# A change to a kernel

A Trainium2 kernel in raw Bass. Each change is traced through the code before it is run; then its result is given, and at the end why.

## The inputs

From the reference program:

~~~python
D_MODEL = 1024
BATCH = 1
SEQ = 1024
DEPTH = 1
SB_HEADS = 8
SB_HEAD_DIM = 64
SB_WIDTH = SB_HEADS * SB_HEAD_DIM
MLA_HEADS = 4
MLA_NOPE_DIM = 128
MLA_ROPE_DIM = 64
MLA_QK_DIM = MLA_NOPE_DIM + MLA_ROPE_DIM
MLA_V_DIM = 128
MLA_Q_RANK = 384
MLA_KV_RANK = 256
MLA_WIDTH = MLA_HEADS * MLA_V_DIM
MIX_WIDTH = SB_WIDTH + MLA_WIDTH
IN_PROJ_WIDTH = 3 * SB_WIDTH + MLA_Q_RANK + MLA_KV_RANK + MLA_ROPE_DIM
D_FF = -(-8 * D_MODEL // (3 * 256)) * 256
N_MOD = 6
BLOCK_Q = 128
ROPE_THETA = 10000.0
EPS = 1e-6
kernel_name = "hymba_sb_mla_adaln_layer"
_drawn_inputs = setup_inputs
def setup_inputs(seed: int = 0) -> dict:
    key = jax.random.key(seed)
    ks = jax.random.split(key, 24)
    f32 = jnp.float32
    def w(k, shape, fan_in):
        return jax.random.normal(k, shape, f32) * (fan_in ** -0.5)
    def gain(k, n):
        return 1.0 + 0.01 * jax.random.normal(k, (DEPTH, n), f32)
    x = jax.random.normal(ks[0], (BATCH, SEQ, D_MODEL), f32)
    c = jax.random.normal(ks[1], (BATCH, D_MODEL), f32)
    offsets = jax.random.randint(ks[2], (BATCH, 1), 0, 512, dtype=jnp.int32)
    positions = offsets + jnp.arange(SEQ, dtype=jnp.int32)[None, :]
    return {
        "x": x,
        "c": c,
        "positions": positions,
        "w_ada": w(ks[3], (DEPTH, D_MODEL, N_MOD * D_MODEL), D_MODEL) * 0.5,
        "b_ada": 0.01 * jax.random.normal(ks[4], (DEPTH, N_MOD * D_MODEL), f32),
        "norm_attn": gain(ks[5], D_MODEL),
        "norm_ffn": gain(ks[6], D_MODEL),
        "w_in": w(ks[7], (DEPTH, D_MODEL, IN_PROJ_WIDTH), D_MODEL),
        "q_a_norm": gain(ks[8], MLA_Q_RANK),
        "w_q_up": w(ks[9], (DEPTH, MLA_Q_RANK, MLA_HEADS * MLA_QK_DIM), MLA_Q_RANK),
        "kv_a_norm": gain(ks[10], MLA_KV_RANK),
        "w_kv_up": w(ks[11], (DEPTH, MLA_KV_RANK, MLA_HEADS * (MLA_NOPE_DIM + MLA_V_DIM)), MLA_KV_RANK),
        "q_norm": gain(ks[12], MLA_QK_DIM),
        "k_nope_norm": gain(ks[13], MLA_NOPE_DIM),
        "k_rope_norm": gain(ks[14], MLA_ROPE_DIM),
        "out_norm_sb": gain(ks[15], SB_WIDTH),
        "out_norm_mla": gain(ks[16], MLA_WIDTH),
        "w_out": w(ks[17], (DEPTH, MIX_WIDTH, D_MODEL), MIX_WIDTH),
        "w_gate": w(ks[18], (DEPTH, D_MODEL, D_FF), D_MODEL),
        "w_up": w(ks[19], (DEPTH, D_MODEL, D_FF), D_MODEL),
        "w_down": w(ks[20], (DEPTH, D_FF, D_MODEL), D_FF),
    }
def setup_inputs(seed=0):
    import zlib
    import numpy as np
    out = dict(_drawn_inputs(seed))
    spreads = {}
    factors = {'b_ada': 3.931,
     'norm_attn': 8.0,
     'norm_ffn': 8.0,
     'q_a_norm': 8.0,
     'kv_a_norm': 8.0,
     'q_norm': 8.0,
     'k_nope_norm': 8.0,
     'k_rope_norm': 8.0,
     'out_norm_sb': 8.0,
     'out_norm_mla': 8.0}
    for name, (base, spread) in spreads.items():
        noise = np.random.default_rng([zlib.crc32(name.encode()), seed]).standard_normal(out[name].shape)
        drawn = base * np.exp(spread * noise) if base else spread * noise
        out[name] = __import__('jax').numpy.asarray(drawn.astype(out[name].dtype))
    for name, factor in factors.items():
        out[name] = (out[name] * factor).astype(out[name].dtype)
    return out
~~~

## The kernel

This version passes the check below. Parts that the changes do not touch are left out, as marked.

~~~python
import numpy as np
from contextlib import ExitStack
import concourse.bass as bass
from concourse import mybir
F32 = mybir.dt.float32
F32R = mybir.dt.float32r
BF16 = mybir.dt.bfloat16
I32 = mybir.dt.int32
ALU = mybir.AluOpType
ACT = mybir.ActivationFunctionType
AX = mybir.AxisListType
P = 128
S = 1024
# ... lines 14 to 16 left out
SBH, SBD = 8, 64
MH, NOPE, ROPE, VD = 4, 128, 64, 128
QK = NOPE + ROPE
# ... lines 20 to 31 left out
W_COLS = [1536, 1664, 1792, 1920, 2048, 2112] + [128 * t for t in range(8)]
N_T = len(W_COLS)
# ... lines 34 to 53 left out
        self.eng, self.sem, self.base, self.n, self.at = eng, sem, 0, 0, 0
# ... lines 55 to 62 left out
        self.at = self.base + i * per
# ... lines 64 to 66 left out
        self.at = self.base
ORDER0 = [7, 1, 5, 3, 2, 4, 0, 6]
ORDER1 = [1, 3, 0, 2, 4, 5, 6, 7]
# ... lines 70 to 75 stand in the diff
BLOCKS = [NT - i for _, i in UNITS]
G0 = [(b + 1) // 2 for b in BLOCKS]
# ... lines 78 to 86 stand in the diff
MLA_GROUPS = [(1, c) for c in range(4)] + [(0, c) for c in range(4)]
# ... lines 88 to 94 stand in the diff
        return nc.alloc_sbuf_tensor_at(name, shape, dt, offset=base + int(kb * 1024))
    ident = at("ident", [P, P], F32, 0)
# ... lines 97 to 128 left out
    WH = [at(f"WH{s}", [P, D], F32R, 10 + 8 * s) for s in range(2)]
    WL = [at(f"WL{s}", [P, D], F32R, 14 + 8 * s) for s in range(2)]
# ... lines 131 to 137 stand in the diff
    sqs = at("sqs", [P, S], F32, 194)
    x_in = at("x_in", [P, KD, S], F32, 106)
# ... lines 140 to 147 left out
    UQH = at("UQH", [P, 3, MH * QK], F32R, 106)
    UQL = at("UQL", [P, 3, MH * QK], F32R, 115)
    UKH = at("UKH", [P, 2, D], F32R, 124)
# ... lines 151 to 167 left out
    QN = at("QN", [P, MH, S], F32, 142)
    KN = at("KN", [P, MH, S], F32, 158)
    VM = at("VM", [P, NT, MH * VD], F32, 174)
    QRK = at("QRK", [P, 3, S], F32, 190)
    VS = at("VS", [P, NT, SBH * SBD], F32, 66)
# ... lines 173 to 178 left out
    mkH = [at(f"mkH{e}", [P, S], F32R, 114 + 16 * e) for e in range(2)]
    mkL = [at(f"mkL{e}", [P, S], F32R, 118 + 16 * e) for e in range(2)]
# ... lines 181 to 190 stand in the diff
    beta = [at(f"beta{s}", [P, S], F32, 142 + 4 * s) for s in range(2)]
    omb = [at(f"omb{s}", [P, S], F32, 150 + 4 * s) for s in range(2)]
    left = [at(f"left{s}", [P, S + 8], F32, 158 + 4.5 * s) for s in range(2)]
    wT = [at(f"wT{s}", [P, S], F32, 167 + 4 * s) for s in range(2)]
    o_sb = at("o_sb", [P, NT, SBH * SBD], F32, 190)
    mixH = [at(f"mixH{c}", [P, S], F32R, kb) for c, kb in enumerate((122, 126, 130, 134, 106, 110, 114, 118))]
    mixL = [at(f"mixL{c}", [P, S], F32R, kb) for c, kb in enumerate((82, 86, 90, 94, 98, 102, 182, 186))]
# ... lines 198 to 224 left out
    dWH = [at(f"dWH{s}", [P, D], F32R, kb) for s, kb in enumerate((122, 50))]
    dWL = [at(f"dWL{s}", [P, D], F32R, kb) for s, kb in enumerate((126, 54))]
    draw = [at(f"draw{s}", [P, D], F32, kb) for s, kb in enumerate((130, 58))]
    TH = [at(f"TH{s}", [P, 512], F32R, kb) for s, kb in enumerate((134, 62))]
    TL = [at(f"TL{s}", [P, 512], F32R, kb) for s, kb in enumerate((136, 64))]
    traw = [at(f"traw{s}", [P, 512], F32, kb) for s, kb in enumerate((138, 146))]
    xres = at("xres", [P, KD, 512], F32, 90)
    yst = at("yst", [P, KD, 512], F32, 106)
    ps = ctx.enter_context(nc.psum_tensor("ps", [P, 8, 512], F32))
    def pair(b, n=S):
# ... lines 235 to 244 stand in the diff
    sem = {n: ctx.enter_context(nc.semaphore(n)) for n in names}
    ada1_in = [ctx.enter_context(nc.semaphore(f"ada1_in{k}")) for k in range(KD // 2)]
    xin_in = [ctx.enter_context(nc.semaphore(f"xin_in{k}")) for k in range(4)]
    sraw_in = [ctx.enter_context(nc.semaphore(f"sraw_in{k}")) for k in range(2)]
# ... lines 249 to 254 stand in the diff
    def after(n):
        return n + 1 + PRIME
# ... lines 257 to 263 left out
    def stick_heads(tt):
        return o_sb[:, ORDER0.index(tt), :]
# ... lines 266 to 293 left out
    def _(sp):
        def load_raw(r, par, i, src):
            if not (isinstance(r, int) and r < 2):
                sp.wait_ge(sem["split_h"], r - 1)
                sp.wait_ge(sem["split_l"], r - 1)
            sp.dma_start(raw[par % 2][:, 0:src.shape[-1]], src).then_inc(raw_in[par % 2], 16)
        sp.dma_start(cols[:], cols_d).then_inc(sem["small_in"], 16)
        sp.dma_start(rows[:], rows_d).then_inc(sem["small_in"], 16)
        sp.dma_start(pos_i[:], pos_d).then_inc(sem["small_in"], 16)
        for k in range(4):
            sp.dma_start(x_in[:, 2 * k:2 * k + 2, :], xT[2 * k:2 * k + 2].rearrange("j p n -> p j n")).then_inc(xin_in[k], 16)
        for j in range(2):
            load_raw(j, j, 0, win_d[j])
        for g in range(KD // 2):
            sp.dma_start(ada1[:, g], ada1_d[g]).then_inc(ada1_in[g], 16)
        step = 0
# ... lines 310 to 318 stand in the diff
            repeat(sp, n, body)
            step += n
        for h in (N_T + 2, N_T + 3):
# ... lines 322 to 327 stand in the diff
                load_raw(r, r, 0, qup_d[k] if k < 3 else kvup_d[k - 3])
            else:
# ... lines 330 to 340 stand in the diff
        for p in range(1, SBH // 2):
            for e in range(2):
                sp.wait_ge(sem["s_qk"], after((p - 1) * NU + 8 * e + 7))
                stack_head(p, e)
        sp.dma_start(x2[:], xT.rearrange("j p n -> p j n")).then_inc(sem["x2_in"], 16)
        sp.wait_ge(sem["s_qk"], after((SBH // 2 - 1) * NU + 7))
        for u in range(2):
            load_raw(raw_index(H_OUT) + u, raw_index(H_OUT) + u, 0, wout_d[u])
        with sp.Fori(0, N_OUT // 2 - 1) as i:
            for u in range(2):
                r = raw_index(H_OUT) + 2 + u
                load_raw(r + 2 * i, r, i, one(wout_d[bass.ds(2 + u + 2 * i, 1)].rearrange("o p n -> p o n")))
        for u in range(2):
            r = raw_index(H_GU) + u
            load_raw(r, r, 0, gu_d[u])
        sp.wait_ge(sem["x2_half"], 4)
        sp.dma_start(x2_d.rearrange("j p n -> p j n"), x2[:]).then_inc(sem["x2_spill"], 16)
        for t in range(2, 2 * N_STD):
            r = raw_index(H_GU) + t
            load_raw(r, r, 0, gu_d[t])
        def load_pair(u):
            f = N_STD + u
            if u >= 2:
                sp.wait_ge(sem["g_l"], NQ * (u - 2) + Q_U2 + 1)
            sp.dma_start(sraw[u % 2][:].rearrange("p g k n -> p g (k n)"), gu_d[2 * f:2 * f + 2].rearrange("g p n -> p g n")).then_inc(sraw_in[u % 2], 16)
        def store_t(f):
            if f < N_STD:
                sp.wait_ge(sem["t_done"], f + 1 + PRIME)
                sp.dma_start(t_d[f], gs[f][:]).then_inc(t_out[f % 2], 16)
            else:
                sp.wait_ge(sem["g_t"], 2 * (f - N_STD) + 2)
                sp.dma_start(t_d[f], tst[f % 2][:]).then_inc(t_out[f % 2], 16)
        sp.wait_ge(sem["pe_tile"], after(H_OUT + N_OUT - 1))
        load_pair(0)
        store_t(0)
        sp.wait_ge(sem["x_l"], 3)
# ... lines 377 to 383 left out
        def load_down(d):
            hf, f = d // NF, d % NF
            if d == 0:
                sp.wait_ge(sem["g_l"], NQ * (NSU - 1))
            elif d == 1:
                sp.wait_ge(sem["g_mm"], NQ * (NSU - 1) + Q_S1 + 1)
            else:
                sp.wait_ge(sem["d_l"], d - 1)
            sp.dma_start(draw[d % 2][:], down_d[f]).then_inc(d_in[d % 2], 16)
            if d < 2:
                if d == 1:
                    sp.wait_ge(sem["g_mm"], NQ * (NSU - 1) + Q_G1 + 1)
            else:
                sp.wait_ge(sem["tl_done"], d - 1)
            if hf == 0:
                sp.wait_ge(t_out[f % 2], 16 * (f // 2 + 1))
            sp.dma_start(traw[d % 2][:], t_d[f, :, 512 * hf:512 * hf + 512]).then_inc(traw_in[d % 2], 16)
# ... lines 401 to 407 left out
    def _(pool):
# ... lines 409 to 427 left out
        def rsqrt(k, row, t0=0, t1=NT):
# ... lines 429 to 434 left out
        pool.wait_ge(sem["kr_ms"], 1)
        nc.gpsimd.tensor_tensor(kre[:], kms[:], nhalf[:, 0:NT], ALU.pow).then_inc(sem["kr_r"], 1)
# ... lines 437 to 450 left out
            pool.wait_ge(sem["q_ms"], m + 1)
            nc.gpsimd.tensor_tensor(rstd[:, s, 0:4], qms[:, s, 0:4], nhalf[:, 0:4], ALU.pow).then_inc(sem["q_r"], 1)
            pool.wait_ge(sem["k_ms"], m + 1)
            nc.gpsimd.tensor_tensor(rstd[:, s, 4:8], qms[:, s, 4:8], nhalf[:, 0:4], ALU.pow).then_inc(sem["rk_done"], 1)
            if m in (2, 6):
                pool.wait_ge(sem["rk_done"], after(m))
            if m == 2:
                pool.wait_ge(sem["kr_turn"], 1)
                rope_key_zero(KRH, 0)
            if m == 6:
                pool.wait_ge(sem["ll_done"], after(NT - 1))
                rope_key_zero(KRL, 0)
        pool.wait_ge(sem["rk_done"], after(NT - 1))
        pool.wait_ge(sem["tr_done"], after(NT - 1))
# ... lines 465 to 467 left out
            pool.wait_ge(sem["m_qk"], after(u))
            o = 64 * (1 - e)
            pool.memset(headKL[e][o:o + 64, :].bitcast(F32), 0.0).then_inc(sem["sk_zero"], 1)
            pool.wait_ge(sem["sk_zero"], e + 1)
# ... lines 472 to 484 left out
        for hf in range(2):
# ... lines 486 to 491 left out
            for o in range(KD):
                pool.wait_ge(sem["y_done"], hf * KD + o + 1)
                pool.dma_start(out_d[o, :, 512 * hf:512 * hf + 512], yst[:, o, :]).then_inc(sem["y_out"], 16)
            pool.wait_ge(sem["y_out"], 16 * KD * (hf + 1))
    @block.scalar
    def _(act):
        for n in ("in_evac", "lh_done", "q_sq", "k_sq", "kv_free", "k_scaled", "t_act", "m_exp", "m_ta", "s_nb", "s_b", "s_ta", "silu_done"):
            act.sem_inc(sem[n], PRIME)
        A = nc.scalar.activation
        def split(h, par, i):
# ... lines 502 to 504 left out
            A(WH[par % 2][:], raw[r % 2][:], ACT.Copy).then_inc(sem["split_h"], 1)
# ... lines 506 to 509 left out
        for j in range(KD):
            act.wait_ge(xin_in[j // 2], 16)
# ... lines 512 to 523 left out
        def in_tile(t, par, i, dst, last=False):
# ... lines 525 to 527 left out
            A(dst, pair(2 * (par % 2)), ACT.Copy).then_inc(sem["in_evac"], 1)
        def in_pair(t0, i):
            for u in range(2):
                t = t0 + 2 * i + u
                dst = one(lowT[:, bass.ds(t, 1), :]) if t0 < 6 else qkT[:, t - 6, :]
                in_tile(t, t0 + u, i, dst)
# ... lines 534 to 538 left out
        act.wait_ge(sem["kr_mm"], 1)
        A(krq[:], pair(4).rearrange("p (t n) -> p t n", t=NT)[:, :, ROPE:P], ACT.Square).then_inc(sem["kr_sq"], 1)
# ... lines 541 to 546 left out
        in_pair(8, 0)
        for k in range(3, 5):
            low_square(k)
        in_pair(10, 0)
        act.wait_ge(sem["kr_rot"], 1)
# ... lines 552 to 557 stand in the diff
        act.wait_ge(sem["low_done"], 5)
        value_out(0)
        value_out(2)
        def up_split(k):
            r = UP_RAW[k]
            act.wait_ge(raw_in[r % 2], 16 * (r // 2 + 1))
            dst, src = (UQH[:, k, :], raw[r % 2][:, 0:MH * QK]) if k < 3 else (UKH[:, k - 3, :], raw[r % 2][:])
            A(dst, src, ACT.Copy).then_inc(sem["split_h"], 1)
        act.wait_ge(sem["ada_acc"], KD + 1)
        for k in range(3):
            up_split(k)
            split(N_T + 5 + k, N_T + 5 + k, 0)
        act.wait_ge(sem["mod2_mm"], KD)
        up_split(3)
        def low_split(m):
            if m >= 2:
                act.wait_ge(sem["kv_mm"], after(m - 2))
            A(LH[m % 2][:], lowT[:, 0:5, token_tile(m)], ACT.Copy).then_inc(sem["lh_done"], 1)
# ... lines 576 to 580 left out
        def mla_split(what, p, e, t=slice(0, S)):
            if p:
                act.wait_ge(sem["m_qk"], after(NU * (p - 1) + (7 if e == 0 else NU - 1)))
            dst, src = {"r": (mrH[p], QRK[:, p, t]), "q": (mqH[e], QN[:, 2 * p + e, t]), "k": (mkH[e], KN[:, 2 * p + e, t])}[what]
            A(dst[:, t], src, ACT.Copy).then_inc(sem["m_h"], 1)
        def rope_key_high(e):
            o = slice(64 * e, 64 * e + 64)
            A(KRH[e][o, :], QRK[o, 2, :], ACT.Copy).then_inc(sem["kr_h"], 1)
        def turn_out(tt):
            act.wait_ge(sem["tr_done"], after(tt))
# ... lines 591 to 594 left out
            A(QN[:, :, token_tile(tt)], ps[:, 4, :].rearrange("p (h n) -> p h n", h=MH), ACT.Copy).then_inc(sem["t_act"], 1)
# ... lines 596 to 604 left out
        def turn_rope(tt):
            A(QRK[:, 0:2, token_tile(tt)], ps[:, 6, 0:2 * P].rearrange("p (h n) -> p h n", h=2), ACT.Copy).then_inc(sem["t_act"], 1)
        def up_tile(m, s):
            kv = ps[:, 2:4, :].rearrange("p b (h c n) -> p (b h) c n", h=2, c=2)
            act.wait_ge(sem["q_mm"], after(m))
            if m:
                act.wait_ge(sem["q_ms"], m)
            A(sqq[:].rearrange("p (b n) -> p b n", b=2), ps[:, 0:2, 0:384], ACT.Square).then_inc(sem["q_sq"], 1)
            if m >= 2:
                act.wait_ge(sem["tr_done"], after(m - 2))
            A(work[s][:, 0:MH * QK].rearrange("p (b n) -> p b n", b=2), ps[:, 0:2, 0:384], ACT.Copy).then_inc(sem["q_copied"], 1)
            if m < NT - 1:
                low_split(m + 1)
            act.wait_ge(sem["kv_mm"], after(m))
            if m:
                act.wait_ge(sem["k_ms"], m)
            A(ksq[:].rearrange("p (h n) -> p h n", h=MH), kv[:, :, 0, :], ACT.Square).then_inc(sem["k_sq"], 1)
            A(work[s][:, 768:1280].rearrange("p (h n) -> p h n", h=MH), kv[:, :, 0, :], ACT.Copy).then_inc(sem["kv_free"], 1)
            A(one3(VM[:, NT - 1 - m:NT - m, :]), kv[:, :, 1, :], ACT.Copy).then_inc(sem["kv_free"], 1)
            if m:
                turn_out(m - 1)
            else:
                act.wait_ge(sem["kr_turn"], 1)
                A(QRK[:, 2, :], pair(6), ACT.Copy).then_inc(sem["kr_out"], 1)
            act.wait_ge(sem["rk_done"], after(m))
            act.wait_ge(sem["kv_free"], 2 * m + 1 + PRIME)
            for h in range(MH):
                o = 768 + 128 * h
                A(work[s][:, o:o + P], work[s][:, o:o + P], ACT.Copy, scale=rstd[:, s, 4 + h:5 + h]).then_inc(sem["k_scaled"], 1)
            if m == 3:
                act.wait_ge(sem["kr_out"], 1)
# ... lines 636 to 640 left out
        for m in range(NT):
            up_tile(m, m % 2)
# ... lines 643 to 655 stand in the diff
            n = G0[v] * P
            A(pmT[v % 2][:, 0:n], ps[:, 4, 0:n], ACT.Copy).then_inc(sem["m_ta"], 1)
        def stick_copy(u):
            i, v = divmod(u, NU)
            act.wait_ge(sem["s_tr"], after(u))
# ... lines 661 to 674 stand in the diff
            A(o_mla[:, tt, :], o_mla[:, tt, :], ACT.Copy, scale=nrs[:, tt:tt + 1]).then_inc(sem["n_scaled"], 1)
        def mla_high(g):
            hf, c = MLA_GROUPS[g]
            act.wait_ge(sem["n_mm"], g + 1)
            A(mixH[4 + c][:, half(hf)], ps[:, MLA_BANK[g], :], ACT.Copy, scale=cols[:, C_ON + 4 + c:C_ON + 5 + c]).then_inc(sem["n_h"], 1)
        def stick_squares(k):
            tt = ORDER1[k]
            act.wait_ge(sem["s_o"], after(SINGLE0 + k))
# ... lines 683 to 687 left out
        def stick_high(g):
            hf, c = STICK_GROUPS[g]
            act.wait_ge(sem["o_mm"], g + 1)
            A(mixH[c][:, half(hf)], ps[:, STICK_BANK[c], :], ACT.Copy, scale=cols[:, C_ON + c:C_ON + c + 1]).then_inc(sem["mix_h"], 1)
        def mla_step(u):
# ... lines 693 to 696 left out
            A(pm[v % 2][:, 0:n], pair(2 * (v % 2), n), ACT.Exp, bias=nmx[:, v:v + 1],
# ... lines 698 to 704 left out
                act.wait_ge(sem["t_dve"], after(NT - 1))
                first_split(LATE)
# ... lines 707 to 713 stand in the diff
            n = stick_blocks(i, v) * P
            if last and SB_OUT <= v < SB_OUT + 2:
                split(H_OUT + v - SB_OUT, H_OUT + v - SB_OUT, 0)
            if i == SBH // 2 - 2 and v < NT:
# ... lines 718 to 724 left out
            if u == 0:
                act.wait_ge(sem["m_qk"], after(NM - 1))
            act.wait_ge(sem["s_qk"], after(u))
            act.wait_ge(sem["s_scan"], after(u - 2))
            A(omb[v % 2][:, 0:n], pair(2 * (v % 2), n), ACT.Sigmoid, scale=-(SBD ** -0.5)).then_inc(sem["s_nb"], 1)
            if u < 2:
                mla_copy(NM - 2 + u, NU - 2 + u)
            else:
                if u == 2:
                    act.wait_ge(sem["m_av"], after(NM - 1))
# ... lines 735 to 744 stand in the diff
                stick_squares(0)
            if last and v == NU - 1:
# ... lines 747 to 760 left out
        for tt in range(4):
            A(stick_heads(tt), stick_heads(tt), ACT.Copy, scale=ors[:, tt:tt + 1]).then_inc(sem["o_scaled"], 1)
# ... lines 763 to 865 left out
    def _(dve):
        for n in ("work_done", "t_dve", "m_max", "m_tv", "m_o", "s_scan", "s_wd", "s_o", "t_done", "ll_done", "x2_done", "sqa_done"):
            dve.sem_inc(sem[n], PRIME)
        V = nc.vector
# ... lines 870 to 895 left out
        def diagonals(k, row, diag, t0=0, t1=NT):
# ... lines 897 to 900 left out
        def wsplit(h, par):
            r = raw_index(par)
            dve.wait_ge(sem["split_h"], h + (r - par) + 1)
            V.tensor_tensor(WL[par % 2][:], raw[r % 2][:], WH[par % 2][:], ALU.subtract).then_inc(sem["split_l"], 1)
# ... lines 905 to 931 left out
        def normalize(j):
            V.tensor_tensor(x_in[:, j, :], x_in[:, j, :], pair(6), ALU.mult).then_inc(sem["xr_done"], 1)
        def h_low(j):
            dve.wait_ge(sem["hH_done"], j + 1)
            dve.wait_ge(sem["h_done"], j + 1)
            V.tensor_tensor(hL[:, j, :], x_in[:, j, :], hH[:, j, :], ALU.subtract).then_inc(sem["hL_done"], 1)
# ... lines 938 to 942 left out
        for g in range(KD // 2):
# ... lines 944 to 948 left out
                normalize(2 * g + 3)
# ... lines 950 to 960 stand in the diff
            V.scalar_tensor_tensor(acc2[:], ada2[:], silu_c[:, bass.ds(step, 1)], acc2[:], ALU.mult, ALU.add).then_inc(sem["ada_acc"], 1)
        wsplit(2, 2)
        ada_step(0)
        repeat(dve, 2, lambda i: in_pair(2, i, i + 1))
        in_pair(6, 0, 3)
        dve.wait_ge(sem["kr_sq"], 1)
        ch(V.reduce_sum(kss[:], krq[:], axis=AX.X))
        ch.sync()
        V.tensor_scalar(kms[:], kss[:], 1.0 / ROPE, EPS, ALU.mult, ALU.add).then_inc(sem["kr_ms"], 1)
        in_pair(8, 0, 4)
        def rotate_keys():
            dve.wait_ge(sem["kr_r"], 1)
# ... lines 973 to 979 left out
            for c, dst in ((0, krc), (1, krs)):
                ch(V.tensor_tensor(dst[:], krn[:], trig[:, :, c, :].unsqueeze(2).broadcast_to([P, NT, 2, HALF]), ALU.mult))
            ch.sync()
            for e in range(2):
                ch(V.tensor_tensor(krr[:, :, e, 0:HALF], krc[:, :, 0, :], krs[:, :, 1, :], ALU.subtract))
                last = V.tensor_tensor(krr[:, :, e, HALF:ROPE], krc[:, :, 1, :], krs[:, :, 0, :], ALU.add)
                last.then_inc(sem["kr_rot"], 1) if e else ch(last)
        rotate_keys()
        in_pair(10, 0, 5)
        for k, (b, n) in enumerate(((6, QR), (4, KVR))):
            dve.wait_ge(sem["low_mm"], k + 1)
# ... lines 991 to 997 stand in the diff
        for k in range(5):
            g = 0 if k < 3 else 1
            dve.wait_ge(sem["stat_bc"], 3 + g)
            V.scalar_tensor_tensor(lowT[:, k, :], lowT[:, k, :], cols[:, C_QA + k:C_QA + k + 1], pair(4 + 2 * g), ALU.mult, ALU.mult).then_inc(sem["low_done"], 1)
        wsplit(N_T + 2, N_T + 2)
        ada_step(7)
        wsplit(N_T + 3, N_T + 3)
        wsplit(N_T + 4, N_T + 4)
        def value_out(tt):
            if tt % 4 == 3:
# ... lines 1008 to 1013 stand in the diff
            V.reduce_sum(mod2[:, 4 * g:4 * g + 4], ps[:, 4 + g % 4, :].rearrange("p (m n) -> p m n", m=4), axis=AX.X).then_inc(sem["mod2_sum"], 1)
        def up_split(k):
            r = UP_RAW[k]
            dve.wait_ge(sem["split_h"], r + 1)
            if k < 3:
                V.tensor_tensor(UQL[:, k, :], raw[r % 2][:, 0:MH * QK], UQH[:, k, :], ALU.subtract).then_inc(sem["split_l"], 1)
            else:
                V.tensor_tensor(UKL[:, k - 3, :], raw[r % 2][:], UKH[:, k - 3, :], ALU.subtract).then_inc(sem["split_l"], 1)
# ... lines 1022 to 1038 left out
        def low_split(m):
            dve.wait_ge(sem["lh_done"], after(m))
            V.tensor_tensor(LL[m % 2][:], lowT[:, 0:5, token_tile(m)], LH[m % 2][:], ALU.subtract).then_inc(sem["ll_done"], 1)
        def turn_out(tt):
            dve.wait_ge(sem["tr_done"], after(tt))
            V.tensor_scalar(KN[:, :, token_tile(tt)], ps[:, 5, :].rearrange("p (h n) -> p h n", h=MH), cols[:, C_KN:C_KN + 1], None, ALU.mult).then_inc(sem["t_dve"], 1)
        def mla_split(what, p, e, k, t=slice(0, S)):
            dve.wait_ge(sem["m_h"], k + 1)
            lo, x, hi = {"r": (mrL[p], QRK[:, p, t], mrH[p]), "q": (mqL[e], QN[:, 2 * p + e, t], mqH[e]), "k": (mkL[e], KN[:, 2 * p + e, t], mkH[e])}[what]
            V.tensor_tensor(lo[:, t], x, hi[:, t], ALU.subtract).then_inc(sem["m_l"], 1)
# ... lines 1049 to 1051 left out
        def rope_key_low(e):
            o = slice(64 * e, 64 * e + 64)
            dve.wait_ge(sem["kr_h"], e + 1)
            V.tensor_tensor(KRL[e][o, :], QRK[o, 2, :], KRH[e][o, :], ALU.subtract).then_inc(sem["kr_l"], 1)
        def up_tile(m, s):
            w = work[s]
            dve.wait_ge(sem["q_sq"], after(m))
            ch(V.reduce_sum(ssq[:, s, 0:4], sqq[:].rearrange("p (h n) -> p h n", h=MH), axis=AX.X))
            ch.sync()
            V.tensor_scalar(qms[:, s, 0:4], ssq[:, s, 0:4], 1.0 / QK, EPS, ALU.mult, ALU.add).then_inc(sem["q_ms"], 1)
            if m < NT - 1:
                low_split(m + 1)
            dve.wait_ge(sem["k_sq"], after(m))
            ch(V.reduce_sum(ssq[:, s, 4:8], ksq[:].rearrange("p (h n) -> p h n", h=MH), axis=AX.X))
            ch.sync()
            V.tensor_scalar(qms[:, s, 4:8], ssq[:, s, 4:8], 1.0 / NOPE, EPS, ALU.mult, ALU.add).then_inc(sem["k_ms"], 1)
# ... lines 1068 to 1070 left out
            dve.wait_ge(sem["q_r"], after(m))
            dve.wait_ge(sem["q_copied"], m + 1)
# ... lines 1073 to 1079 left out
            for c, dst in ((0, rope_c), (1, rope_s)):
                tab = trig[:, NT - 1 - m, c, :].unsqueeze(1).unsqueeze(1).broadcast_to([P, MH, 2, HALF])
                ch(V.tensor_tensor(dst[:], x, tab, ALU.mult))
            ch.sync()
            if m >= 2:
                dve.wait_ge(sem["tr_done"], after(m - 2))
            ch(V.tensor_tensor(rot[s][:, :, 0:HALF], rope_c[:, :, 0, :], rope_s[:, :, 1, :], ALU.subtract))
            V.tensor_tensor(rot[s][:, :, HALF:ROPE], rope_c[:, :, 1, :], rope_s[:, :, 0, :], ALU.add).then_inc(sem["work_done"], 1)
# ... lines 1088 to 1090 left out
        value_out(5)
        up_split(4)
# ... lines 1093 to 1117 stand in the diff
            dve.wait_ge(sem["m_av"], after(u))
            V.reciprocal(rden[:, k:k + 1], den[:, k:k + 1]).then_inc(sem["m_max"], 1)
            dve.wait_ge(sem["m_max"], maxima(u + 4, u + 1))
            V.tensor_scalar(o_mla[:, qt, (2 * p + e) * VD:(2 * p + e + 1) * VD], ps[:, 6 + k % 2, 0:VD], rden[:, k:k + 1], None, ALU.mult).then_inc(sem["m_o"], 1)
        def mla_step(u):
            p, v = divmod(u, NU)
            n = BLOCKS[v] * P
            dve.wait_ge(sem["m_qk"], after(u))
            V.reduce_max(nmx[:, v:v + 1], pair(2 * (v % 2), n), axis=AX.X, negate=True).then_inc(sem["m_max"], 1)
# ... lines 1127 to 1132 left out
            if u == 2:
                first_split(3, LATE)
# ... lines 1135 to 1141 stand in the diff
            if last_head(i, k):
                dve.wait_ge(sem["s_av"], after(u))
                V.tensor_copy(stick_heads(ORDER1[k - NT])[:, (SBH - 1) * SBD:], ps[:, bank, 0:SBD]).then_inc(sem["s_o"], 1)
            elif k % OUT_GROUP == OUT_GROUP - 1:
                w = OUT_GROUP
                dve.wait_ge(sem["s_av"], after(u))
                h, v = divmod(u, NT)
                V.tensor_copy(o_sb[:, v + 1 - w:v + 1, h * SBD:(h + 1) * SBD], by_heads(ps[:, bank, c + SBD - w * SBD:c + SBD])).then_inc(sem["s_o"], 1)
        def stick_step(u):
            i, v = divmod(u, NU)
            last = i == SBH // 2 - 1
            n = stick_blocks(i, v) * P
            dve.wait_ge(sem["s_nb"], after(u))
            dve.wait_ge(sem["s_wd"], after(u - 2))
            V.tensor_tensor_scan(left[v % 2][:, 1:n], omb[v % 2][:, 0:n - 1], omb[v % 2][:, 0:n - 1], 1.0, ALU.mult, ALU.bypass).then_inc(sem["s_scan"], 1)
            if u < 2:
                mla_copy(MH // 2 - 1, NU - 2 + u)
            dve.wait_ge(sem["s_b"], after(u))
            dve.wait_ge(sem["s_scan"], after(u))
            V.tensor_tensor(beta[v % 2][:, 0:n], beta[v % 2][:, 0:n], left[v % 2][:, 0:n], ALU.mult).then_inc(sem["s_wd"], 1)
            if u < 3:
# ... lines 1163 to 1172 stand in the diff
                dve.wait_ge(sem["n_sq"], NT)
                V.tensor_scalar(nms[:], nss[:], 1.0 / 512, EPS, ALU.mult, ALU.add).then_inc(sem["n_ms"], 1)
            if last and v >= NU - 2:
                mla_low(v - NU + 2)
        def mla_low(g):
            hf, c = MLA_GROUPS[g]
            dve.wait_ge(sem["n_h"], g + 1)
            V.scalar_tensor_tensor(mixL[4 + c][:, half(hf)], ps[:, MLA_BANK[g], :], cols[:, C_ON + 4 + c:C_ON + 5 + c], mixH[4 + c][:, half(hf)],
                                   ALU.mult, ALU.subtract).then_inc(sem["n_l"], 1)
# ... lines 1182 to 1185 left out
        def stick_low(g):
            hf, c = STICK_GROUPS[g]
            dve.wait_ge(sem["mix_h"], g + 1)
            V.scalar_tensor_tensor(mixL[c][:, half(hf)], ps[:, STICK_BANK[c], :], cols[:, C_ON + c:C_ON + c + 1], mixH[c][:, half(hf)],
                                   ALU.mult, ALU.subtract).then_inc(sem["mix_l"], 1)
# ... lines 1191 to 1207 left out
        for tt in range(4, NT):
# ... lines 1209 to 1211 left out
        dve.wait_ge(sem["x2_in"], 16)
        dve.wait_ge(sem["sqa_zero"], 1)
        def out_tile(t, par, b):
# ... lines 1215 to 1218 left out
            V.scalar_tensor_tensor(xt, pair(b), mod2[:, bass.ds(t, 1)], xt, ALU.mult, ALU.add).then_inc(sem["x2_done"], 1)
# ... lines 1220 to 1392 left out
    def _(pe):
# ... lines 1394 to 1419 left out
        for tt in range(NT):
            last = nc.tensor.transpose(ps[:, 4 + tt // 4, tt % 4 * P:(tt % 4 + 1) * P], sqs[:, tt * P:(tt + 1) * P], ident[:])
        last.then_inc(sem["x_turned"], 1)
        def mod1_rows(g):
# ... lines 1424 to 1428 left out
            pe.wait_ge(ada1_in[g], 16)
# ... lines 1430 to 1444 left out
        mod1_columns(0)
        def in_pair(t0, i):
# ... lines 1447 to 1452 stand in the diff
            if n < KD:
                w = slice(n * P, (n + 1) * P)
                pe.wait_ge(sem["hH_done"], n + 1)
                for k, l in enumerate((WH, WL)):
# ... lines 1457 to 1474 left out
        def low_sums(k):
# ... lines 1476 to 1478 left out
            last.then_inc(sem["low_mm"], 1)
        pe.wait_ge(sem["in_evac"], after(5))
        for tt in range(NT):
            last = nc.tensor.transpose(ps[:, 4 + tt // 4, tt % 4 * P:(tt % 4 + 1) * P], lowT[:, 5, tt * P:(tt + 1) * P], ident[:])
        last.then_inc(sem["kr_mm"], 1)
        in_pair(8, 0)
        low_sums(0)
        in_pair(10, 0)
        pe.wait_ge(sem["kr_rot"], 1)
        low_sums(1)
        in_pair(12, 0)
        broadcast(1, diagl[0], 4)
        broadcast(2, diagl[1], 6)
        def value_slot(n):
            h, half_pass, c = N_T + n, n // N_V, n % N_V
            pe.wait_ge(sem["split_l"], raw_index(h) + 1)
            for b in range(4):
# ... lines 1496 to 1501 stand in the diff
                for u in range(2):
# ... lines 1503 to 1523 left out
        def turn(m):
            pe.wait_ge(sem["work_done"], after(m))
            pe.wait_ge(sem["k_scaled"], 4 * m + 4 + PRIME)
# ... lines 1527 to 1529 left out
            else:
                pe.wait_ge(sem["kr_out"], 1)
# ... lines 1532 to 1538 left out
            last.then_inc(sem["tr_done"], 1)
        def up_tile(m, s):
            pe.wait_ge(sem["ll_done"], after(m))
            if m:
                pe.wait_ge(sem["q_copied"], m)
# ... lines 1544 to 1546 left out
            last.then_inc(sem["q_mm"], 1)
            if m:
                pe.wait_ge(sem["kv_free"], 2 * m + PRIME)
# ... lines 1550 to 1556 left out
            last.then_inc(sem["kv_mm"], 1)
# ... lines 1558 to 1562 left out
                last.then_inc(sem["kr_turn"], 1)
# ... lines 1564 to 1568 left out
        pe.wait_ge(sem["q_copied"], NT)
        for _ in range(WARM_MLA):
            mm(ps[:, 0, 0:P], identb[:], identb[:], start=True, stop=True)
        pe.wait_ge(sem["kv_free"], 2 * NT + PRIME)
# ... lines 1573 to 1615 left out
            pe.wait_ge(sem["s_wd"], after(u))
            pe.wait_ge(sem["s_ta"], after(u - 1))
            for k in range(b):
                last = nc.tensor.transpose(ps[:, 4 + k // 4, k % 4 * P:(k % 4 + 1) * P], beta[v % 2][:, k * P:(k + 1) * P], ident[:])
            last.then_inc(sem["s_tr"], 1)
# ... lines 1621 to 1625 left out
                pe.wait_ge(sem["s_o"], after(SINGLE0 + v - NT - 2))
            elif v % OUT_GROUP == 0:
                pe.wait_ge(sem["s_o"], after(u // OUT_GROUP - 2))
            pe.wait_ge(sem["s_ta"], after(u))
# ... lines 1630 to 1632 left out
            last.then_inc(sem["s_av"], 1)
# ... lines 1634 to 1655 left out
                pe.wait_ge(sem["sk_zero"], 1)
            elif u == NU // 2:
                pe.wait_ge(sem["sk_zero"], 2)
# ... lines 1659 to 1667 left out
                pe.wait_ge(sem["s_ta"], after(NS - 5))
            else:
                pe.wait_ge(sem["s_b"], after(NS - {1: 6, 3: 5, 0: 2, 2: 1}[bank]))
# ... lines 1671 to 1684 left out
                    pe.wait_ge(sem["s_b"], after(u - 2))
# ... lines 1686 to 1696 left out
        def values(n):
            if n < NM:
                mla_values(n // NU, n % NU)
            else:
                u = n - NM
                if u == 0:
                    pe.wait_ge(sem["m_o"], after(NM - 2))
                elif u == OUT_GROUP:
                    pe.wait_ge(sem["m_o"], after(NM - 1))
                stick_values(u // NU, u % NU)
# ... lines 1707 to 1738 left out
        pe.wait_ge(sem["s_o"], after(SINGLE0 + NT - 1))
        mla_part(1, 1)
        pe.wait_ge(sem["n_l"], 8)
        pe.wait_ge(sem["s_ta"], after(NS - 1))
# ... lines 1743 to 1870 left out
def kernel(**inputs):
# ... lines 1872 to 1878 left out
    arrays = {
# ... lines 1880 to 1891 left out
        "kvup": c(g["w_kv_up"][0].reshape(2, P, D)),
        "wout": c(g["w_out"][0].reshape(KD, P, KD, P).transpose(2, 1, 0, 3).reshape(KD, P, D)),
        "gu": c(np.stack([g["w_gate"][0], g["w_up"][0]]).reshape(2, KD, P, NF, P).transpose(3, 0, 2, 1, 4).reshape(2 * NF, P, D)),
        "down": c(g["w_down"][0].reshape(NF, P, D)),
    }
    nc = bacc.Bacc("TRN2", target_bir_lowering=False, num_devices=1)
# ... lines 1898 to 1905 stand in the diff
~~~

## The check

Each version is built for the chip and then run in the instruction-level simulator with its race detector on. The run must end, and the outputs must be finite and agree with the reference within bounds. A version can fail by a data race, a semaphore race, a deadlock, NaN or inf, wrong values, a read of memory that it has not written, or a refusal by the build. The simulator fills memory that was never written with NaN and refuses most reads of bytes that still belong to an earlier tile.

## Change 1, to the kernel above

~~~diff
--- before.py
+++ after.py
@@ -70,6 +70,7 @@
 UNITS = [(e, i) for e in range(2) for i in ORDER0]
 NU = len(UNITS)
 LAG = 3
+QKL = {6: (0, 1), 7: (1, 1), 8: (0, 2), 9: (1, 2), 10: (2, 1), 11: (3, 1), 12: (2, 2), 13: (4, 1)}
 NM, NS = MH // 2 * NU, SBH // 2 * NU
 WARM = 40
 WARM_MLA = 44
@@ -78,9 +79,9 @@
 G1_BEFORE = [sum(b > 1 for b in BLOCKS[:k]) for k in range(NU + 1)]
 NG1 = G1_BEFORE[NU]
 SPLIT_AT = {(0, 3): ("q", 0, 1), (0, 5): ("k", 0, 1), (0, 9): ("r", 1, 0), (0, 10): ("q", 1, 0), (0, 12): ("k", 1, 0),
-            (1, 1): ("q", 1, 1), (1, 3): ("k", 1, 1), (1, 10): ("stick q", 0, 0), (1, 12): ("stick k", 0, 0)}
+            (1, 1): ("q", 1, 1), (1, 3): ("k", 1, 1)}
 SPLIT_ORDER = [("r", 0, 0), ("q", 0, 0), ("k", 0, 0)] * 2 + list(SPLIT_AT.values())
-SB_Q, SB_K, SB_OUT = 4, 6, 11
+SB_OUT = 11
 HEAD_DMAS = 5
 OUT_GROUP = 4
 SINGLE0 = SBH * NT // OUT_GROUP - NT // OUT_GROUP
@@ -88,7 +89,7 @@
 MLA_BANK = [1, 3, 5, 1, 3, 0, 2, 1]
 STICK_GROUPS = [(0, c) for c in range(4)] + [(1, c) for c in range(4)]
 STICK_BANK = [3, 0, 2, 1]
-def build(nc, xT, cols_d, rows_d, pos_d, ada1_d, ada2_d, win_d, qup_d, kvup_d, wout_d, gu_d, down_d, x2_d, t_d, out_d):
+def build(nc, xT, cols_d, rows_d, pos_d, ada1_d, ada2_d, win_d, qup_d, kvup_d, wout_d, gu_d, down_d, x2_d, t_d, qkl_d, out_d):
     ctx = ExitStack()
     base = 16512
     def at(name, shape, dt, kb):
@@ -131,7 +132,8 @@
     raw = [at(f"raw{s}", [P, D], F32, 26 + 4 * s) for s in range(2)]
     hH = at("hH", [P, KD, S], F32R, 142)
     hL = at("hL", [P, KD, S], F32R, 174)
-    qkT = at("qkT", [P, 8, S], F32, 34)
+    qkT = at("qkT", [P, 8, S], F32R, 34)
+    qkl = [at(f"qkl{s}", [P, S], F32R, kb) for s, kb in enumerate((78, 138, 66, 70, 74))]
     lowT = at("lowT", [P, 6, S], F32, 82)
     ada1 = at("ada1", [P, KD // 2, KD, 4 * P], F32, 34)
     acc1 = [at(f"acc1{s}", [P, 4 * P], F32, 102 + 2 * s) for s in range(2)]
@@ -181,10 +183,6 @@
     mrH = [at("mrH0", [P, S], F32R, 138), at("mrH1", [P, S], F32R, 142)]
     mrL = [at("mrL0", [P, S], F32R, 202), at("mrL1", [P, S], F32R, 158)]
     o_mla = at("o_mla", [P, NT, MH * VD], F32, 82)
-    pairQH = at("pairQH", [P, S], F32R, 106)
-    pairQL = at("pairQL", [P, S], F32R, 110)
-    pairKH = at("pairKH", [P, S], F32R, 114)
-    pairKL = at("pairKL", [P, S], F32R, 118)
     headQ = [at("headQ0", [P, S], F32R, 98), at("headQ1", [P, S], F32R, 122)]
     headKH = [at("headKH0", [P, S], F32R, 102), at("headKH1", [P, S], F32R, 126)]
     headKL = [at("headKL0", [P, S], F32R, 138), at("headKL1", [P, S], F32R, 130)]
@@ -235,10 +233,10 @@
         return ps[:, b:b + 2, :].rearrange("p b n -> p (b n)")[:, 0:n]
     names = """small_in pool_const trig_args trig_done silu_c_done x_sq x_add x_turned stat_ms stat_r stat_diag stat_bc silu_zero ada_part acc1_done mod1_mm a1_done
         xr_done h_done hH_done hL_done split_h split_l pe_tile in_evac ada2_in ada_acc mod2_mm mod2_sum low_sq low_add low_mm low_done
-        dve lh_done ll_done q_mm kv_mm q_sq k_sq q_ms q_r k_ms q_copied rk_done kv_free kr_mm kr_sq kr_ms kr_r kr_rot kr_turn kr_out k_scaled work_done tr_done
+        dve hl_done lh_done ll_done q_mm kv_mm q_sq k_sq q_ms q_r k_ms q_copied rk_done kv_free kr_mm kr_sq kr_ms kr_r kr_rot kr_turn kr_out k_scaled work_done tr_done
         t_act t_dve v_mm v_even v_odd kr_zero left_one kr_h kr_l
         m_h m_l m_qk m_max m_exp m_tr m_ta m_tv m_av m_o
-        sk_zero s_h s_l s_qk s_nb s_b s_scan s_wd s_tr s_ta s_av s_o
+        sk_zero s_qk s_nb s_b s_scan s_wd s_tr s_ta s_av s_o
         n_sq n_ms n_r n_scaled n_mm n_h n_l o_sq o_ms o_r o_scaled o_mm mix_h mix_l x2_in sqa_zero sqa_done x2_done x2_half half_mm x2_sq x2_spill r2_mm xn2_done h2H_done
         h2L_done h2f_done silu_done t_done x_s x_h x_l g_s g_h g_l g_mm g_s1 g_c g_silu g_t
         d_h d_l th_done tl_done d_tile d_mm xres_in y_done y_out""".split()
@@ -249,6 +247,7 @@
     d_in = [ctx.enter_context(nc.semaphore(f"d_in{k}")) for k in range(2)]
     t_out = [ctx.enter_context(nc.semaphore(f"t_out{k}")) for k in range(2)]
     traw_in = [ctx.enter_context(nc.semaphore(f"traw_in{k}")) for k in range(2)]
+    qkl_out = xin_in + ada1_in[:1]
     head_in = [ctx.enter_context(nc.semaphore(f"head_in{e}")) for e in range(2)]
     raw_in = [ctx.enter_context(nc.semaphore(f"raw_in{k}")) for k in range(2)]
     block = ctx.enter_context(nc.Block())
@@ -310,9 +309,15 @@
         def load_ada(s):
             sp.wait_ge(sem["ada_acc"], s + 1)
             sp.dma_start(ada2[:], ada2_d[s]).then_inc(sem["ada2_in"], 16)
+        def store_low(t):
+            s, n = QKL[t]
+            sp.wait_ge(sem["hl_done"], t - 5)
+            sp.dma_start(qkl_d[t - 6], qkl[s][:].bitcast(F32)).then_inc(qkl_out[s], 16)
         for t0, n in SEGMENTS:
             def body(i, t0=t0, step=step):
                 for u in range(2):
+                    if t0 + u - 2 in QKL:
+                        store_low(t0 + u - 2)
                     load_raw(t0 + 2 + 2 * i + u, t0 + u, i, one(win_d[bass.ds(t0 + 2 + 2 * i + u, 1)].rearrange("o p n -> p o n")))
                 sp.wait_ge(sem["ada_acc"], step + i + 1)
                 sp.dma_start(ada2[:], one(ada2_d[bass.ds(step + i, 1)].rearrange("o p n -> p o n"))).then_inc(sem["ada2_in"], 16)
@@ -322,6 +327,7 @@
             load_raw(h, h, 0, win_d[h])
             if h == N_T + 2:
                 load_ada(KD - 1)
+            store_low(h - 4)
         for r in range(N_T + N_V, N_IN + N_UP):
             if r in UP_RAW:
                 k = UP_RAW.index(r)
@@ -330,11 +336,13 @@
                 load_raw(r, r, 0, win_d[N_T + (WIN_RAW.index(r) - N_T) % N_V])
         def stack_head(p, e):
             own, other = slice(64 * e, 64 * e + 64), slice(64 - 64 * e, 128 - 64 * e)
-            sp.wait_ge(sem["s_h"], 2 * p + 2)
-            sp.wait_ge(sem["s_l"], 2 * p + 2)
-            for dst, src in ((headQ[e][own, :], pairQH[own, :]), (headQ[e][other, :], pairQL[own, :]), (headKH[e][own, :], pairKH[own, :]),
-                             (headKH[e][other, :], pairKH[own, :]), (headKL[e][own, :], pairKL[own, :])):
-                sp.dma_start(dst.bitcast(F32), src.bitcast(F32)).then_inc(head_in[e], 16)
+            for dst, src in ((headQ[e][own, :], qkT[own, p, :].bitcast(F32)), (headQ[e][other, :], qkl_d[p, own, :]),
+                             (headKH[e][own, :], qkT[own, 4 + p, :].bitcast(F32)), (headKH[e][other, :], qkT[own, 4 + p, :].bitcast(F32)),
+                             (headKL[e][own, :], qkl_d[4 + p, own, :])):
+                sp.dma_start(dst.bitcast(F32), src).then_inc(head_in[e], 16)
+        for s, n in QKL.values():
+            sp.wait_ge(qkl_out[s], 16 + 16 * n)
+        sp.wait_ge(sem["m_qk"], after(NU + 7))
         stack_head(0, 0)
         sp.wait_ge(sem["m_qk"], after(2 * NU - 1))
         stack_head(0, 1)
@@ -552,6 +560,8 @@
         in_pair(12, 0)
         def value_out(tt):
             act.wait_ge(sem["v_mm"], tt - tt // 4 + 1)
+            if tt < 6:
+                act.wait_ge(qkl_out[2 + tt // 2], 48 if tt < 2 else 32)
             A(VS[:, tt, :], ps[:, tt % 4, :], ACT.Copy).then_inc(sem["v_even"], 1)
         for h in range(N_T + 1, N_T + 5):
             split(h, h, 0)
@@ -643,13 +653,6 @@
         def first_split(t):
             for what in "rqk":
                 mla_split(what, 0, 0, t)
-        def next_split(what, p, e):
-            if what == "stick q":
-                stick_q(p)
-            elif what == "stick k":
-                stick_k(p)
-            else:
-                mla_split(what, p, e)
         def mla_copy(u, v):
             act.wait_ge(sem["m_tr"], after(u))
             act.wait_ge(sem["m_av"], after(u - 2))
@@ -661,14 +664,6 @@
             act.wait_ge(sem["s_av"], after(u - 2))
             n = stick_blocks(i, v) * P
             A(wT[v % 2][:, 0:n], pair(4, n), ACT.Copy).then_inc(sem["s_ta"], 1)
-        def stick_q(p):
-            if p == 0:
-                act.wait_ge(sem["m_qk"], after(NU + 7))
-            for e in range(2):
-                act.wait_ge(head_in[e], 16 * HEAD_DMAS * p)
-            A(pairQH[:], qkT[:, p, :], ACT.Copy).then_inc(sem["s_h"], 1)
-        def stick_k(p):
-            A(pairKH[:], qkT[:, 4 + p, :], ACT.Copy).then_inc(sem["s_h"], 1)
         def mla_squares(tt):
             A(junk[:], o_mla[:, tt, :], ACT.Square, accum_out=nss[:, tt:tt + 1]).then_inc(sem["n_sq"], 1)
         def mla_scale(tt):
@@ -707,7 +702,7 @@
             if u == 4:
                 rope_key_high(1)
             if (p, v) in SPLIT_AT:
-                next_split(*SPLIT_AT[p, v])
+                mla_split(*SPLIT_AT[p, v])
         def stick_step(u):
             i, v = divmod(u, NU)
             last = i == SBH // 2 - 1
@@ -735,10 +730,6 @@
                 stick_copy(u - 2)
             act.wait_ge(sem["s_tr"], after(u - 2))
             A(beta[v % 2][:, 0:n], pair(2 * (v % 2), n), ACT.Sigmoid, scale=SBD ** -0.5).then_inc(sem["s_b"], 1)
-            if v == SB_Q and not last:
-                stick_q(i + 1)
-            if v == SB_K and not last:
-                stick_k(i + 1)
             if last and v == NU - 2:
                 mla_high(0)
                 mla_high(1)
@@ -950,11 +941,22 @@
             h_low(2 * g + 1)
             if g + 1 < KD // 2:
                 scale_shift(g + 1)
-        def in_pair(t0, i, step=None):
-            for u in range(2):
-                wsplit(t0 + 2 * i + u + 1, t0 + u + 1)
-            if step is not None:
-                ada_step(step)
+        def in_pair(t0, i, step):
+            wsplit(t0 + 2 * i + 1, t0 + 1)
+            if t0 in QKL:
+                head_low(t0)
+            wsplit(t0 + 2 * i + 2, t0 + 2)
+            ada_step(step)
+            if t0 + 1 in QKL:
+                head_low(t0 + 1)
+        def head_low(t):
+            s, n = QKL[t]
+            dve.wait_ge(sem["in_evac"], after(t))
+            if s >= 2:
+                dve.wait_ge(sem["low_mm"], 1 if t == 10 else 2)
+            if n > 1:
+                dve.wait_ge(qkl_out[s], 16 * n)
+            V.tensor_tensor(qkl[s][:], pair(2 * (t % 2)), qkT[:, t - 6, :], ALU.subtract).then_inc(sem["hl_done"], 1)
         def ada_step(step):
             dve.wait_ge(sem["ada2_in"], 16 * (step + 1))
             dve.wait_ge(sem["ada_acc"], step + 1)
@@ -991,7 +993,9 @@
             ch(V.reduce_sum(lss[:, k, :], pair(b).rearrange("p (t n) -> p t n", t=NT), axis=AX.X))
             ch.sync()
             V.tensor_scalar(ms[:, 1 + k, :], lss[:, k, :], 1.0 / n, EPS, ALU.mult, ALU.add).then_inc(sem["stat_ms"], 1)
+        dve.wait_ge(qkl_out[1], 48)
         diagonals(1, 1, diagl[0])
+        dve.wait_ge(qkl_out[0], 48)
         diagonals(2, 2, diagl[1])
         in_pair(12, 0, 6)
         wsplit(N_T + 1, N_T + 1)
@@ -1008,6 +1012,8 @@
                 dve.wait_ge(sem["pe_tile"], after(N_T + tt))
             else:
                 dve.wait_ge(sem["v_mm"], tt - tt // 4 + 1)
+            if tt < 6:
+                dve.wait_ge(qkl_out[2 + tt // 2], 48 if tt < 2 else 32)
             V.tensor_copy(VS[:, tt, :], ps[:, tt % 4, :]).then_inc(sem["v_odd"], 1)
         def mod2_sum(g):
             dve.wait_ge(sem["mod2_mm"], g + 1)
@@ -1093,25 +1099,12 @@
         value_out(7)
         for m in range(NT):
             up_tile(m, m % 2)
-        def next_split(what, p, e):
-            if what == "stick q":
-                stick_q(p)
-            elif what == "stick k":
-                stick_k(p)
-            else:
-                mla_split(what, p, e, SPLIT_ORDER.index((what, p, e)))
         def mla_copy(i, v):
             if BLOCKS[v] > 1:
                 dve.wait_ge(sem["m_tr"], after(i * NU + v))
                 dve.wait_ge(sem["m_av"], after(i * NU + v - 2))
                 n0, n = G0[v] * P, BLOCKS[v] * P
                 V.tensor_copy(pmT[v % 2][:, n0:n], ps[:, 5, 0:n - n0]).then_inc(sem["m_tv"], 1)
-        def stick_q(p):
-            dve.wait_ge(sem["s_h"], 2 * p + 1)
-            V.tensor_tensor(pairQL[:], qkT[:, p, :], pairQH[:], ALU.subtract).then_inc(sem["s_l"], 1)
-        def stick_k(p):
-            dve.wait_ge(sem["s_h"], 2 * p + 2)
-            V.tensor_tensor(pairKL[:], qkT[:, 4 + p, :], pairKH[:], ALU.subtract).then_inc(sem["s_l"], 1)
         def mla_finish(u):
             p, k = divmod(u, NU)
             e, qt = UNITS[k]
@@ -1135,7 +1128,7 @@
             if u == 4:
                 rope_key_low(1)
             if (p, v) in SPLIT_AT:
-                next_split(*SPLIT_AT[p, v])
+                mla_split(*SPLIT_AT[p, v], SPLIT_ORDER.index(SPLIT_AT[p, v]))
         def stick_output(u):
             i, k = divmod(u, NU)
             bank, c = stick_out(i, k)
@@ -1163,10 +1156,6 @@
                 mla_finish(NM - 3 + u)
             else:
                 stick_output(u - 3)
-            if v == SB_Q and not last:
-                stick_q(i + 1)
-            if v == SB_K and not last:
-                stick_k(i + 1)
             if last and SB_OUT <= v < SB_OUT + 2:
                 wsplit(H_OUT + v - SB_OUT, H_OUT + v - SB_OUT)
             if i == SBH // 2 - 2 and v == NT + 2:
@@ -1447,6 +1436,8 @@
             for u in range(2):
                 t = t0 + 2 * i + u
                 pe.wait_ge(sem["in_evac"], after(t - 2))
+                if t0 + u - 2 in QKL:
+                    pe.wait_ge(sem["hl_done"], t0 + u - 2 - 5)
                 proj_tile(t, t0 + u, 2 * u, hH, hL)
         pe.wait_ge(sem["split_l"], 2)
         for n in range(KD + LAG):
@@ -1496,6 +1487,7 @@
                 t = 4 * half_pass + b
                 if n == 0 and b % 2 == 0:
                     pe.wait_ge(sem["in_evac"], after(N_T - 2 + b // 2))
+                    pe.wait_ge(sem["hl_done"], N_T - 2 + b // 2 - 5)
                 if n == N_V:
                     pe.wait_ge(sem["v_odd" if b % 2 else "v_even"], b // 2 + 1)
                 x = slice(t * P, t * P + P)
@@ -1898,8 +1890,9 @@
     aps = {k: nc.dram_tensor(k, v.shape, mybir.dt.from_np(v.dtype), kind="ExternalInput").ap() for k, v in arrays.items()}
     x2_d = nc.dram_tensor("x2_spill_d", (KD, P, S), F32, kind="Internal").ap()
     t = nc.dram_tensor("t_spill_d", (NF, P, S), F32, kind="Internal").ap()
+    qkl = nc.dram_tensor("qkl_spill_d", (8, P, S), F32, kind="Internal").ap()
     out = nc.dram_tensor("out", (KD, P, S), F32, kind="ExternalOutput").ap()
     build(nc, aps["xT"], aps["cols"], aps["rows"], aps["pos"], aps["ada1"], aps["ada2"], aps["win"], aps["qup"],
-          aps["kvup"], aps["wout"], aps["gu"], aps["down"], x2_d, t, out)
+          aps["kvup"], aps["wout"], aps["gu"], aps["down"], x2_d, t, qkl, out)
     r = run(nc, [arrays], core_ids=[0])
     return c(r.results[0]["out"].reshape(D, S).T[::-1][None])
~~~

### Trace

1. Hunks in order.
- Constants: `QKL` added; the stick entries leave `SPLIT_AT`; `SB_Q`, `SB_K` go.
- `build` gains `qkl_d`.
- `qkT` becomes F32R at 34 KB. New `qkl` slots, 4 KB each, at 78, 138, 66, 70, 74. The `pairQH/QL/KH/KL` tiles (106..122) go.
- Semaphores: `hl_done` added, `s_h`, `s_l` removed; `qkl_out = xin_in + ada1_in[:1]`.
- SP: `store_low` in the load loop and after loads 16 and 17; `stack_head` now reads `qkT` and `qkl_d` and drops its two waits; new waits precede `stack_head(0, 0)`.
- ACT: waits in `value_out`; `stick_q`, `stick_k`, `next_split` removed.
- DVE: `in_pair` reordered with `head_low`; waits before `diagonals` and in `value_out`; stick splits removed.
- PE: `hl_done` waits in `in_pair` and `value_slot`.
- `kernel`: an Internal DRAM tensor (8, P, S).

2. Arithmetic and legality of `head_low`. `V.tensor_tensor(qkl[s][:], pair(2 * (t % 2)), qkT[:, t - 6, :], ALU.subtract)` has one PSUM input, one SBUF input and an SBUF output, all 4-byte. ACT writes the rounded high part into `qkT`; the low part is the PSUM value minus it, the split formerly made later. DMA views are bitcast to F32 on both sides. Values agree.

3. Semaphore counts. Do the reused semaphores start at 16? Each `xin_in[k]` receives one load, and so does `ada1_in[0]`. The n-th store leaves 16+16n. Slot 0: t=6 gives 32, t=8 gives 48. `head_low(8)` waits `16 * 2` = 32, so store 6 has landed before the slot is rewritten. Slot 2: t=10 then t=12, ending at 48; slots 3 and 4 end at 32. The waits in `value_out` (48 for tt 0, 1; 32 for tt 2..5) match. Only one store per slot is in flight, so no partial counts mix. The old waits for 16 precede tile evacuation, hence precede any store.

4. `hl_done`: DVE runs t = 6, 7, ..., 13 in order, giving 1..8, and `t - 5` gives the same numbers. It is not primed and nothing uses `after` on it.

5. PSUM reuse. Tile t occupies banks 2(t%2), 2(t%2)+1. `head_low(6)` waits `in_evac` for tile 6, so ACT has finished with those banks. PE tile 8 waits `hl_done` 1, tile 11 waits 4 (t=9), tile 13 waits 6. Value slots with n=0: b=0 waits 7, b=2 waits 8. DVE's reads finish before each rewrite.

6. Can the new waits close a cycle? Trip t0=6: wsplit 7, `head_low(6)`, wsplit 8, ada 3, `head_low(7)`; the ada 3 load is in SP body t0=6. SP body t0=8 stores 6, loads raw 10, stores 7, loads raw 11. Tile 7 and wsplit 8 need only raw already loaded. Middle trip t0=10: `head_low(10)` needs `low_mm` 1, issued by PE before tile 10. `head_low(11)` needs `low_mm` 2, issued after tile 11 and `kr_rot`; `rotate_keys()` comes before `in_pair(10, 0, 5)`. Pool's part in `low_add` is left out, so it is not guessed at. Last trip t0=12: `head_low(12)` needs store 10, which SP issues before raw 14; wsplit 14 needs raw 14, also ahead of store 11's place in the queue. Stores 12 and 13 follow loads 16 and 17, whose splits stop at indices 14 and 15. No cycle appears in the printed lines.

7. Slot bytes. `VS` is 66..82, so it covers slots 2, 3, 4, 0. Tiles 6 and 7 lie over slot 0 without a wait in `value_out`; DVE has `dve.wait_ge(qkl_out[0], 48)`, and ACT reaches `value_out` through `low_done` 5, which DVE posts later. That orders them. The scratch tiles at 66..78 and `diagl` are declared in omitted lines.

8. First `stack_head`. SP waits all final `qkl_out` counts, so the DRAM reads follow the stores. `sp.wait_ge(sem["m_qk"], after(NU + 7))` covers the last e=0 unit of the second MLA pair. What lay at 98..106 is not printed. `headKL0` at 138 replaces `mrH0`, whose reader was pair 0. The later `stack_head(0, 1)` still waits for `2 * NU - 1`.

9. What did the removed waits also protect? Formerly `stack_head(p, e)` waited `s_h` and `s_l` at 2p+2. ACT and DVE were the only readers of `qkT` visible there, so at p=3 those counts meant that every `qkT` read had finished. Now the DMAs themselves read `qkT[own, p, :]` and `qkT[own, 4 + p, :]`, and only `head_in[e]` marks their end. Who next writes 34..66?

10. Straight after the loop SP issues `sp.dma_start(x2[:], xT.rearrange("j p n -> p j n")).then_inc(sem["x2_in"], 16)`. No wait lies between it and `stack_head(3, 1)`. The `x2` declaration is in omitted lines, so its address must come from space. It holds 8 × 1024 × 4 bytes = 32 KB per partition. At that moment, from printed declarations: 10..34 is WH/WL/raw, loaded next for `H_OUT`; 66..82 is `VS`; 82..98 `o_mla`; 98..106 headQ0/headKH0; 122..134 the second head; 138..142 headKL0; 142..175 beta, omb, left, wT; 190..206 `o_sb`. The gaps are 106..122 (16 KB), 134..138 and 175..190 (15 KB). Below 10 KB and above 206 KB neither has 32 KB. Only 34..66, exactly `qkT`, can hold it; the load's place after the last `qkT` user agrees.

11. Run the last trip. p=3, e=1: SP waits `s_qk` for unit 47, then issues five DMAs. Three read `qkT[64:128, 3]` (46..50 KB) and `qkT[64:128, 7]` (62..66 KB). The next instruction writes all 128 partitions of 34..66, those bytes included. Does the shared queue order them? The Trainium skill's DMA page says nothing orders DMAs across the 16 engines and that an author's only ordering is the completion semaphore. Within one engine and queue an earlier read is over once a later descriptor completes, but a 64-partition copy and a 128-partition copy need not put the same bytes on the same engine. `s_qk` at 47 concerns the previous pair's matmuls, not these DMAs; the next wait, for unit 55, comes after `x2` was issued. Even `stack_head(3, 0)` is unwaited on SP: PE's use of its arrival gates units 48 onward, while the `x2` issue waits only for 47. The reads and the overwrite are unordered.

12. Remaining places. Later heads rewrite `headQ[e]` after the `s_qk` of their last reader, unchanged. `mla_split(*SPLIT_AT[p, v], SPLIT_ORDER.index(SPLIT_AT[p, v]))` keeps the indices, since the stick entries stood last.

13. Weighing: counts, banks and slot reuse close as far as printed. The `x2` load over `qkT` has lost its protection on every schedule, because the wait went with `s_h`/`s_l` and none on `head_in` replaces it. The forecast is a data race between the last head-stacking DMAs and the `x2` load; wrong scores in the last head pair would be its possible later effect.

Verdict before the run: it fails with a data race (chance of passing: 10 in 100).

### Result

The version failed with a data race.

~~~text
RaceCondition: Single-core race (core 0)
WRITE(x2_196) without proper synchronization with prior op READ(qkT_90) that updates head_in0 to 256, but this WRITE only waited on head_in0 >= 240. Both are SDMA packets (numbered per (queue, engine) ring, over the whole run, in the order their producers registered them): prior is packets on HWDGE queue of SP (qSPDynamicHW) engines 0,1,2,3,4,5,6,7,8,9,10,11,12,13,14,15 (#84 on engine 0); current is packets on HWDGE queue of SP (qSPDynamicHW) engines 0,1,2,3,4,5,6,7,8,9,10,11,12,13,14,15 (#94 on engine 0): the two DMAs spray these bytes over their engines differently (or the simulator does not [cut]
Prior Instruction I-446 :  SP DMACopy wait:S[s_qk]>=42 out=[dt.float32@headQ0_164_set:[[1024, 64], [1, 1024]]] in=[dt.float32@qkT_90_set+3072:[[8192, 64], [1, 1024]]] queue=qSPDynamicHW mode=Copy oob_is_err=True cce_op=AluOpType.bypass single_packet=False ant_dge_precooked=False  update:S[head_in0]+=16
Current Instruction I-457 :  SP DMACopy out=[dt.float32@x2_196_set:[[8192, 128], [1024, 8], [1, 1024]]] in=[dt.float32@xT_set:[[1024, 128], [131072, 8], [1, 1024]]] queue=qSPDynamicHW mode=Copy oob_is_err=True cce_op=AluOpType.bypass single_packet=False ant_dge_precooked=True  update:S[x2_in]+=16
~~~

## Trying a fix

Step 11 found it: the message's prior READ is `stack_head(3, 0)`'s first copy from `qkT`, raising `head_in0` from 240 to 256; the WRITE is the `x2` load. The repair waits on SP for all four heads of both semaphores: 16 × 5 × 4 = 320 each.

~~~diff
--- before.py
+++ after.py
@@ -351,4 +351,6 @@
                 sp.wait_ge(sem["s_qk"], after((p - 1) * NU + 8 * e + 7))
                 stack_head(p, e)
+        for e in range(2):
+            sp.wait_ge(head_in[e], 16 * HEAD_DMAS * (SBH // 2))
         sp.dma_start(x2[:], xT.rearrange("j p n -> p j n")).then_inc(sem["x2_in"], 16)
         sp.wait_ge(sem["s_qk"], after((SBH // 2 - 1) * NU + 7))
~~~

At 320 on both semaphores every stacking copy has completed, so no read of `qkT` remains when `x2` is written. The count is exact, and all the copies are issued earlier on SP, so the waits close no cycle. What remains is a later fault that this race hid, such as a use of the bytes of the removed pair tiles at 106 to 122 KB; the `mixH` writes there come long after the MLA matmuls, so a pass is likely. Chance of passing: 88 in 100.

The patched version passed the check.

The pass confirms that the two waits on `head_in` remove the reported race and that the check finds no later fault behind it; the patched version was not run on a chip. The patch cures the fault: no stacking copy is still reading `qkT` when the load starts. It gives up the overlap of the `x2` load with the last stacking copies.

## Why change 1 failed

The deciding rule is from the Trainium skill's DMA page: nothing orders DMAs across the 16 engines, so a DMA that overwrites bytes which an earlier one may read on a different engine must be ordered after the earlier one's completion, as by a wait on its semaphore or through a chain of waits. Before the change, the stacking DMAs read only the pair tiles, and the waits on `s_h` and `s_l` covered the reads of `qkT`. By that rule a chip is exposed too, likelier through `stack_head(3, 1)`, issued just before the load (not run).

The trace in hindsight. Steps 9 to 11 decided it, and they hold.

Step 11 ran the e = 1 reads first and added that `stack_head(3, 0)` "is unwaited on SP"; the message names the latter.

Step 10 inferred the address of `x2` from free space because its declaration is left out; the message confirms the overlap with `qkT`. Step 11's remark on PE gating units 48 onward rests on left-out lines; the message's count for `head_in0` agrees with it.

The patched version passes, so the counts, PSUM reuse and slot reuse of steps 3 to 8 caused no other failure under the check.

To carry over. When a staging copy is removed so that DMAs read the source buffer themselves, check that whatever next overwrites that buffer is ordered after those DMAs' completion, by a wait on their semaphores or through a chain of waits. Sharing SP's queue puts a later write after an earlier read only within one queue of one DMA engine, and the packets of two DMAs may be spread over the engines differently.
